# A change to a kernel

A Trainium2 kernel in raw Bass. Each change is traced through the code before it is run; then its result is given, and at the end why.

## The inputs

From the reference program:

~~~python
D_MODEL = 2048
BATCH = 1
SEQ = 256
DEPTH = 1
PLE_DIM = 256
HGRN_HEADS = 8
HGRN_HEAD_DIM = 128
HGRN_WIDTH = HGRN_HEADS * HGRN_HEAD_DIM
HGRN_CHUNK = 64
MOBA_HEADS = 8
MOBA_HEAD_DIM = 128
MOBA_WIDTH = MOBA_HEADS * MOBA_HEAD_DIM
MOBA_BLOCK = 256
MOBA_TOPK = 3
MOBA_QBLOCK = 64
ROPE_THETA = 10000.0
N_GROUPS = 4
EXPERTS_PER_GROUP = 8
N_EXPERTS = N_GROUPS * EXPERTS_PER_GROUP
TOPK_IN_GROUP = 2
D_EXPERT = 512
MOE_ROW_BLOCK = 128
IN_COLS = 4 * HGRN_WIDTH + 3 * MOBA_WIDTH + 2 * D_MODEL
EPS = 1e-6
NEG_INF = -1e30
kernel_name = "hybrid_hgrn2_moba_hmoe_block"
_drawn_inputs = setup_inputs
def setup_inputs(seed: int = 0) -> dict:
    key = jax.random.key(seed)
    ks = jax.random.split(key, 20)
    f32 = jnp.float32
    nrm = lambda k, shape, s: jax.random.normal(k, shape, f32) * s
    gain = lambda k, shape: 1.0 + 0.02 * jax.random.normal(k, shape, f32)
    return {
        "x": nrm(ks[0], (BATCH, SEQ, D_MODEL), 1.0),
        "p": nrm(ks[1], (DEPTH, BATCH, SEQ, PLE_DIM), 1.0),
        "norm_mix_g": gain(ks[2], (DEPTH, D_MODEL)),
        "w_in": nrm(ks[3], (DEPTH, D_MODEL, IN_COLS), D_MODEL ** -0.5),
        "hgrn_lb_raw": nrm(ks[4], (DEPTH + 1, HGRN_WIDTH), 0.5),
        "hgrn_norm_g": gain(ks[5], (DEPTH, HGRN_HEAD_DIM)),
        "w_up_hgrn": nrm(ks[6], (DEPTH, HGRN_WIDTH, D_MODEL), HGRN_WIDTH ** -0.5),
        "w_up_moba": nrm(ks[7], (DEPTH, MOBA_WIDTH, D_MODEL), MOBA_WIDTH ** -0.5),
        "w_out": nrm(ks[8], (DEPTH, D_MODEL, D_MODEL), D_MODEL ** -0.5),
        "norm_ffn_g": gain(ks[9], (DEPTH, D_MODEL)),
        "w_router_group": nrm(ks[10], (DEPTH, D_MODEL, N_GROUPS), D_MODEL ** -0.5),
        "w_router_expert": nrm(ks[11], (DEPTH, D_MODEL, N_EXPERTS), D_MODEL ** -0.5),
        "w_exp_gate": nrm(ks[12], (DEPTH, N_EXPERTS, D_MODEL, D_EXPERT), D_MODEL ** -0.5),
        "w_exp_up": nrm(ks[13], (DEPTH, N_EXPERTS, D_MODEL, D_EXPERT), D_MODEL ** -0.5),
        "w_exp_down": nrm(ks[14], (DEPTH, N_EXPERTS, D_EXPERT, D_MODEL), D_EXPERT ** -0.5),
        "norm_ple_g": gain(ks[15], (DEPTH, D_MODEL)),
        "w_ple_gate": nrm(ks[16], (DEPTH, D_MODEL, D_MODEL), D_MODEL ** -0.5),
        "w_ple_proj": nrm(ks[17], (DEPTH, PLE_DIM, D_MODEL), PLE_DIM ** -0.5),
        "norm_final_g": gain(ks[18], (D_MODEL,)),
    }
def setup_inputs(seed=0):
    import zlib
    import numpy as np
    out = dict(_drawn_inputs(seed))
    spreads = {}
    factors = {'hgrn_norm_g': 3.319, 'norm_ple_g': 49.601, 'norm_final_g': 8.09, 'norm_ffn_g': 2.817}
    for name, (base, spread) in spreads.items():
        noise = np.random.default_rng([zlib.crc32(name.encode()), seed]).standard_normal(out[name].shape)
        drawn = base * np.exp(spread * noise) if base else spread * noise
        out[name] = __import__('jax').numpy.asarray(drawn.astype(out[name].dtype))
    for name, factor in factors.items():
        out[name] = (out[name] * factor).astype(out[name].dtype)
    return out
~~~

## The kernel

This version passes the check below. Parts that the changes do not touch are left out, as marked.

~~~python
from contextlib import ExitStack
import concourse.bass as bass
import numpy as np
from concourse import mybir
F32 = mybir.dt.float32
F32R = mybir.dt.float32r
I32 = mybir.dt.int32
U8 = mybir.dt.uint8
ALU = mybir.AluOpType
ACT = mybir.ActivationFunctionType
AX = mybir.AxisListType
P = 128
TOK = 256
TT = TOK // P
D = 2048
DC = D // P
HEADS = 8
HW = HEADS * P
EXPERTS, GROUPS = 32, 4
PER_GROUP = EXPERTS // GROUPS
FE = 512
FC = FE // P
SLOTS = 2 * TOK
WIN = 64
PLE = 256
EPS = 1e-6
SCALE = float(P) ** -0.5
RING = 3
HALF = 4096
BITE = 1024
PER_HALF = HALF // BITE
BUFS = 4
MAX_PASSES = EXPERTS + SLOTS // WIN
MAX_PAIRS = MAX_PASSES // 2
TIMES = MAX_PASSES + 2
N_IN, N_UP, N_OUT, N_PLE = 22, 8, 4, 4
IN_BITES, UP_BITES = DC // 2, HEADS // 2
FIRST_UP = N_IN * IN_BITES
FIRST_OUT = FIRST_UP + N_UP * UP_BITES
DENSE = FIRST_OUT + N_OUT * IN_BITES
PASS = 24
PAIR = 2 * PASS
assert DENSE % (PER_HALF * RING) == 0 and PASS % (PER_HALF * RING) == 0
DENSE_HALVES, PLE_HALVES = DENSE // PER_HALF, N_PLE * IN_BITES // PER_HALF
U_HF, U_HI, U_HOG, U_MQ, U_MV, U_GA, U_GB, U_UPH, U_UPM, U_OUT, U_END = (
# ... lines 46 to 51 stand in the diff
AT_FOLD_G, AT_FOLD_U, AT_SELT = 12, 20, 16
AT_GATE_OUT, AT_SILU, AT_UP_OUT, AT_HID, AT_SELT_OUT = 11, 16, 19, 24, 21
AT_Y, AT_COMB = 2, 2
LAG = 3
CONSTS = dict(ident=128, rot=128, cos=256, sin=256, causal=128, before=128, ones=128, zeros=64, desc=8, fold=64, times=42)
LEARNED = dict(g_mix=16, g_ffn=16, g_ple=16, g_hgrn=1, lb_raw=16)
def last_bite(block):
    return block * IN_BITES + IN_BITES - 1 if block < N_IN else (
        FIRST_UP + (block - N_IN + 1) * UP_BITES - 1 if block < N_IN + N_UP
        else FIRST_OUT + (block - N_IN - N_UP + 1) * IN_BITES - 1)
def at_rotate(k):
    return last_bite(U_MQ // 2 + k // 2) + 4 + 2 * (k % 2)
def block_ending(g):
    for block in range(N_IN + N_UP + N_OUT):
        if last_bite(block) == g:
            return block
    return None
def columns(table):
    out, at = {}, 0
    for name, n in table.items():
        out[name] = (at, at + n)
        at += n
    return out, at
CONST_AT, N_CONST = columns(CONSTS)
LEARNED_AT, N_LEARNED = columns(LEARNED)
def build_layer(nc, x, pt, halves, ple_proj, learned, router, consts, iota_row, masks, w_gate, w_up,
                w_down, g_final, out):
    projected = nc.dram_tensor("projected", [TT, P, D], F32).ap()
    gate_v = w_gate.rearrange("e (p j) f -> e p (j f)", p=P).rearrange("e p (two f) -> two e p f", two=2)
    up_v = w_up.rearrange("e (p j) f -> e p (j f)", p=P).rearrange("e p (two f) -> two e p f", two=2)
    down_v = w_down.rearrange("e (two c p) d -> two e p c d", two=2, p=P)
    with ExitStack() as ctx:
        def sb(name, shape, dt=F32):
            return ctx.enter_context(nc.sbuf_tensor(name, shape, dt))
        def sem(name):
            return ctx.enter_context(nc.semaphore(name))
# ... lines 88 to 102 left out
        stat = sb("stat", [P, 192])
# ... lines 104 to 132 left out
        XW = SLOTS + WIN
# ... lines 134 to 149 left out
        sel = over("sel", work_at, SLOTS, TT * SLOTS)[:, :].rearrange("p (t s) -> p t s", t=TT)
# ... lines 151 to 156 left out
        iota = work[:, 0:SLOTS]
# ... lines 158 to 171 left out
        EXPERT_OF, SLOT_OF, OFF_OF, PASSES, PAIRS = 0, TIMES, 2 * TIMES, 3 * TIMES, 3 * TIMES + 1
# ... lines 173 to 185 left out
        names = ("sq_done ms_ready root_ready h_ready hT_bank hT_hi_out hT_out rot_ready roped "
                 "fk_sig lvl_ready lvl_done off_copied o_ready osq_done oms_ready oroot_ready on_ready oT_ready "
                 "oh_hi_out oh_done s_ready mx_ready exp_done pn_ready pT_ready pT_out pv_ready om_out om_hi_out "
                 "om_done lb_exp lb_max sum_ready merged_hi_out merged_ready x_again router_in logits_ready "
                 "gexp_in gexp_out wexp_in wexp_out onehot_ready counts_ready sel_ready big_filled "
                 "big_act big_dve padded tab_ready win_hi_out win_ready cols_ready pair_ready selT_ready selT_out gu_out folded "
# ... lines 192 to 194 left out
        block = ctx.enter_context(nc.Block())
# ... lines 196 to 212 left out
        @block.sync
        def _(sp):
# ... lines 215 to 277 left out
            sp.wait_ge(s["win_ready"], passes + 2)
# ... lines 279 to 293 left out
        @block.gpsimd
        def _(pool):
# ... lines 296 to 305 left out
                pool.wait_ge(s["merged_hi_out"], i + 1)
                tt(lo, part, hi.bitcast(F32), ALU.subtract).then_inc(s["merged_ready"], 1)
            def window(a, slot, hi_count):
                src = xg_T[:, :, bass.ds(slot, WIN)]
                copy(win[a][:, :, 0:WIN], src).then_inc(s["win_hi_out"], 1)
                pool.wait_ge(s["win_hi_out"], hi_count)
                tt(wait_taker, ident[0:1, 0:1], ident[0:1, 0:1], ALU.mult).then_inc(s["win_hi_out"], 1)
                tt(win[a][:, :, WIN:P], src, win[a][:, :, 0:WIN].bitcast(F32), ALU.subtract)\
                    .then_inc(s["win_ready"], 1)
            pool.wait_ge(s["h_split"], 4)
            tt(h_lo[:, :], h_tok, h_hi[:, :].bitcast(F32), ALU.subtract).then_inc(s["h_lo_ready"], 1)
            pool.wait_ge(s["big_act"], DC)
            nc.gpsimd.memset(xg_T[:, :, SLOTS:XW], 0.0).then_inc(s["padded"], 1)
            for a in range(2):
                other = rows_of[1 - a]
                nc.gpsimd.memset(hid_hi[a][:, :, other].bitcast(F32), 0.0).then_inc(s["padded"], 1)
                nc.gpsimd.memset(hid_lo[a][:, :, other].bitcast(F32), 0.0).then_inc(s["padded"], 1)
            pool.wait_ge(s["padded"], 5)
            def index(first, n, top):
                return pool.value_load(tab[0:1, bass.ds(n + first, 1)], min_val=0, max_val=top)
            def pair_part(n, count, turned=None):
                slots = [index(SLOT_OF + a, n, SLOTS) for a in range(2)]
                offs = [index(OFF_OF + a, n, WIN) for a in range(2)]
                if turned is not None:
                    pool.wait_ge(s["selT_ready"], turned)
                for a in range(2):
                    copy(sel_cols[:, :, rows_of[a]], selw[:, :, bass.ds(slots[a], WIN)]).then_inc(s["cols_ready"], 1)
                for a in range(2):
                    copy(own[:, rows_of[a]], steps[:, bass.ds(offs[a], WIN)]).then_inc(s["cols_ready"], 1)
                pool.wait_ge(s["cols_ready"], count)
# ... lines 336 to 343 stand in the diff
                for a in range(2):
                    slot = index(SLOT_OF + a + 2, m * 2, SLOTS)
                    pool.wait_ge(bite_used, start + (at[a] + GU))
                    window(a, slot, m * 4 + (2 * a + 3))
                pair_part(m * 2 + 2, m * 4 + 8, m + 1)
            next_pair(0, DENSE, FIRST_AT)
            with pool.Fori(1, pairs) as m:
                next_pair(m, pair_start(m), PAIR_AT)
        @block.scalar
        def _(act):
            count = [0]
            def then(ins):
                count[0] += 1
                ins.then_inc(act_step, 1)
                act.wait_ge(act_step, count[0])
            def squares(n, into, src):
                for t in range(TT):
                    if n == 0:
                        act.wait_ge(x_in[t], 16)
                    nc.scalar.activation(into[:, t * D:(t + 1) * D], src[t], ACT.Square,
                                         accum_out=stat[:, 2 * n + t:2 * n + t + 1]).then_inc(s["sq_done"], 1)
            def root_table():
                nc.scalar.activation(stat[:, 190:191], stat[:, 8:9], ACT.Sqrt)
            def part_squares(v):
                c, t = v // 2, v % 2
                w = slice(512 * c, 512 * (c + 1))
                nc.scalar.activation(squares_of[t][:, w], x_t[t][:, w], ACT.Square,
                                     accum_out=stat[:, 16 + 4 * t + c:17 + 4 * t + c]).then_inc(s["sq_done"], 1)
            def root(n):
                act.wait_ge(s["ms_ready"], n + 1)
                nc.scalar.activation(stat[:, 8 + 2 * n:10 + 2 * n], stat[:, 8 + 2 * n:10 + 2 * n],
# ... lines 375 to 403 left out
            lb = stat[:, 32:48]
# ... lines 405 to 425 left out
                    nc.scalar.activation(mv_tok[:, t * HW + 512 * c:t * HW + 512 * (c + 1)], bank[:, :],
                                         ACT.Copy).then_inc(free, 1)
                elif u < U_UPH:
                    if u == U_GA:
                        act.wait_ge(s["lvl_done"], LEVELS)
                        act.wait_ge(s["off_copied"], 1)
                    if u == U_GB:
                        act.wait_ge(s["s_ready"], 2)
                    dst, base = (gate_a, U_GA) if u < U_GB else (gate_b, U_GB)
                    w = slice(512 * (u - base), 512 * (u - base + 1))
                    nc.scalar.activation(dst[:, w], bank[:, :], ACT.Sigmoid).then_inc(free, 1)
            def softmax(r):
                act.wait_ge(s["mx_ready"], r + 1)
                sm = xtok[:, 1536 * r:1536 * (r + 1)].rearrange("p (h s) -> p h s", h=4)
                for h in range(4):
                    for t, (a, b) in enumerate(((0, 128), (128, 384))):
                        k = 4 * t + h
                        nc.scalar.activation(sm[:, h, a:b], sm[:, h, a:b], ACT.Exp,
                                             bias=stat[:, 112 + k:113 + k], scale=SCALE,
                                             accum_out=stat[:, 120 + k:121 + k]).then_inc(s["exp_done"], 1)
            for g in range(LAG, DENSE + LAG):
                if g >= BUFS:
                    hi_dense(g)
                block = block_ending(g - LAG)
                if block is not None and block < U_UPH // 2:
                    evacuate(2 * block)
                    evacuate(2 * block + 1)
                if block == U_END // 2 - 1:
                    root_table()
                if block is not None and block >= U_OUT // 2:
# ... lines 456 to 462 stand in the diff
                    act.wait_ge(s["lvl_done"], LEVELS)
                    nc.scalar.activation(sc_off, big[:, 0:1024].rearrange("p (h t) -> p h t", h=HEADS),
                                         ACT.Copy).then_inc(s["off_copied"], 1)
                if g == AT_O + LAG:
                    act.wait_ge(s["o_ready"], 1)
                    act.wait_ge(s["roped"], 8)
                    nc.scalar.activation(work[:, :], big[:, :], ACT.Square).then_inc(s["osq_done"], 1)
                if g == AT_O + LAG + 2:
                    act.wait_ge(s["oms_ready"], 1)
                    nc.scalar.activation(stat[:, 48:64], stat[:, 48:64], ACT.Sqrt).then_inc(s["oroot_ready"], 1)
                if g == AT_OT + LAG:
                    act.wait_ge(s["oT_ready"], 1)
                    act.wait_ge(s["lvl_done"], LEVELS)
                    nc.scalar.activation(oh_hi[:, :], big[:, :], ACT.Copy, scale=learnt("g_hgrn"))\
                      .then_inc(s["oh_hi_out"], 1)
                for r, at in enumerate(AT_ATT):
                    if g == at + LAG + 2:
                        softmax(r)
                    if g == at + 20:
                        act.wait_ge(s["pv_ready"], r + 1)
                        nc.scalar.activation(work[:, 1024 * r:1024 * (r + 1)], mid[:, :], ACT.Copy)\
                          .then_inc(s["om_out"], 1)
            root(1)
            def projected_out(v):
                act.wait_ge(s["proj_done"], v + 1)
                if v >= 4:
                    act.wait_ge(proj_saved[v % 4], 16)
                nc.scalar.activation(stage[:, v % 4, :], proj_bank(v), ACT.Copy).then_inc(s["proj_out"], 1)
            projected_out(0)
            projected_out(1)
            act.wait_ge(s["h_ready"], 2 * TT)
            for t in range(TT):
                w = slice(t * D, (t + 1) * D)
                for dst in (h_hi, h_tok):
                    nc.scalar.activation(dst[:, w], x_t[t], ACT.Copy, scale=stat[:, 10 + t:11 + t])\
# ... lines 498 to 509 left out
            for j in range(DC):
# ... lines 511 to 514 left out
                nc.scalar.activation(xg_T[:, j, 0:SLOTS], big[:, 512 * (j % 4):512 * (j % 4 + 1)], ACT.Copy,
# ... lines 516 to 538 left out
            for b in range(LAG, PAIR - DOWN + LAG):
# ... lines 540 to 543 left out
            with act.Fori(1, pairs) as m:
                for b in range(LAG, PAIR + LAG):
# ... lines 546 to 551 left out
            for b in range(LAG, DOWN + LAG + 1):
                hi_later(pairs, b)
                if b == LAG:
# ... lines 555 to 557 left out
            act.wait_ge(s["win_ready"], pairs * 2 + 2)
# ... lines 559 to 569 left out
            for b in range(LAG + 1, N_PLE * IN_BITES + LAG):
                if b < N_PLE * IN_BITES:
                    hi_later(pairs, DOWN + b)
                if (b - LAG) % IN_BITES == 1 and b - LAG > IN_BITES:
                    part_of_x4((b - LAG) // IN_BITES - 1)
                if (b - LAG) % IN_BITES == IN_BITES - 1:
                    for t in range(TT):
                        v = 2 * ((b - LAG) // IN_BITES) + t
                        if t == 0:
                            act.wait_ge(s["p_first"], v // 2 + 1)
                        else:
                            act.wait_ge(bite_used, pair_start(pairs) + (DOWN + b - LAG + 1))
# ... lines 582 to 589 left out
            nc.scalar.activation(times_g[:, D:2 * D], times_g[:, D:2 * D], ACT.Copy, scale=stat[:, 15:16])\
                .then_inc(s["fin_act"], 1)
        @block.vector
        def _(dve):
            count = [0]
            tt, ts, stt = nc.vector.tensor_tensor, nc.vector.tensor_scalar, nc.vector.scalar_tensor_tensor
            def then(ins):
                count[0] += 1
                ins.then_inc(dve_step, 1)
                dve.wait_ge(dve_step, count[0])
            def factors(n):
                parts = n > 0
                dve.wait_ge(s["sq_done"], 8 * n + 2)
                r = stat[:, 8 + 2 * n:10 + 2 * n]
                if parts:
                    then(nc.vector.tensor_reduce(r, stat[:, 16:24].rearrange("p (t c) -> p t c", t=TT), AX.X, ALU.add))
                ts(r, r if parts else stat[:, 0:2], 1.0 / D, EPS, ALU.mult, ALU.add).then_inc(s["ms_ready"], 1)
                dve.wait_ge(s["root_ready"], n + 1)
                if n == 3:
                    nc.vector.reciprocal(r, r).then_inc(s["r_ready"], 1)
                    dve.wait_ge(s["r_ready"], 1)
                    return r
                then(nc.vector.reciprocal(r, r))
# ... lines 613 to 616 left out
            def turned(n, gain):
                for j in range(DC):
                    dve.wait_ge(s["hT_bank"], DC * n + 2 * (j // 2) + 2)
                    q = (j // 2 % 4) * 512 + 256 * (j % 2)
                    ts(hT[:, j, :], big[:, q:q + 256], gain[:, j:j + 1], None, ALU.mult)\
                        .then_inc(s["big_dve"], 1)
            def turned_lo(k, gain):
                for j in range(DC):
                    dve.wait_ge(s["hT_hi_out"], DC * k + 2 * (j // 2) + 2)
                    q = (j // 2 % 4) * 512 + 256 * (j % 2)
                    stt(hT_lo[:, j, :], big[:, q:q + 256], gain[:, j:j + 1], hT_hi[:, j, :].bitcast(F32),
                        ALU.mult, ALU.subtract).then_inc(s["hT_out"], 1)
                    if k == 0 and j in (3, 7):
                        lo_dense(j // 2 - 1)
                        lo_dense(j // 2)
            def lo(slot, quarter, buf, ready):
                at = slice(BITE * buf, BITE * (buf + 1))
                dve.wait_ge(hi_ready, ready)
                tt(bite_lo[:, at], ring[slot][:, BITE * quarter:BITE * (quarter + 1)], bite_hi[:, at].bitcast(F32),
                   ALU.subtract).then_inc(lo_ready, 1)
            def lo_dense(g):
                lo(g // PER_HALF % RING, g % PER_HALF, g % BUFS, g + 1)
            def lo_later(m, b):
                slot, quarter, buf, _, number = later(m, b)
                lo(slot, quarter, buf, number + 1)
            factors(0)
            turned_lo(0, learnt("g_mix"))
            dve.wait_ge(masks_in, 16)
            then(nc.vector.tensor_copy(mask[:, :, :], work[:, 0:7 * P].rearrange("p (n t) -> p n t", n=7)))
            lb = stat[:, 32:48]
            raw = learnt("lb_raw")
# ... lines 648 to 659 stand in the diff
                for h in range(2 * (u - U_HF), 2 * (u - U_HF) + 2):
                    w = slice(TOK * h, TOK * (h + 1))
                    ts(f_T[:, w], f_T[:, w], lbc[:, h:h + 1], lbv[:, h:h + 1], ALU.mult, ALU.add)
                    ins = ts(k_T[:, w], k_T[:, w], lbc[:, h:h + 1], None, ALU.mult)
                then(ins)
            def rope(k):
                raw_u = (mq_T, mk_T)[k // 4][:, 512 * (k % 4):512 * (k % 4 + 1)].rearrange("p (h t) -> p h t", h=2)
                tmp = work[:, 0:512].rearrange("p (h t) -> p h t", h=2)
                wide = lambda n: const(n).unsqueeze(1).broadcast_to([P, 2, TOK])
                dve.wait_ge(s["rot_ready"], k + 1)
                rot_ps = mid[:, 0:512].rearrange("p (h t) -> p h t", h=2)
                then(tt(tmp, rot_ps, wide("sin"), ALU.mult))
                then(tt(raw_u, raw_u, wide("cos"), ALU.mult))
                ins = tt(raw_u, raw_u, tmp, ALU.add)
                ins.then_inc(s["roped"], 1)
                dve.wait_ge(s["roped"], k + 1)
            def level(n):
                dve.wait_ge(s["lvl_done"], n + 1)
                sc = xtok[:, 0:2048].rearrange("p (m t) -> p m t", m=16)
                ps = big[:, :].rearrange("p (m t) -> p m t", m=16)
                if n == 0:
                    then(tt(sc, ps, ident.unsqueeze(1).broadcast_to([P, 16, P]), ALU.mult))
                    tt(q_T, q_T, f_T, ALU.mult).then_inc(s["lvl_ready"], 1)
                    dve.wait_ge(s["lvl_ready"], n + 2)
                    return
                if n < LEVELS - 1:
                    L = 1 << (n - 1)
                    then(nc.vector.copy_predicated(sc, mask[:, n - 1, :].unsqueeze(1).broadcast_to([P, 16, P]), ps))
                    m = HEADS * TOK // (2 * L)
                    two = lambda ap: ap.rearrange("p (m two l) -> p m two l", m=m, two=2)
# ... lines 690 to 696 left out
                    ts(stat[:, 188:189], lbv[:, 0:1], 1.0, None, ALU.mult).then_inc(s["lvl_ready"], 1)
            def hgrn_mean():
                dve.wait_ge(s["osq_done"], 1)
                r = stat[:, 48:64]
                then(nc.vector.tensor_reduce(r, work[:, :].rearrange("p (m v) -> p m v", m=16), AX.X, ALU.add))
                ts(r, r, 1.0 / P, EPS, ALU.mult, ALU.add).then_inc(s["oms_ready"], 1)
            def hgrn_norm():
                r = stat[:, 48:64]
                dve.wait_ge(s["oroot_ready"], 1)
                then(nc.vector.reciprocal(r, r))
# ... lines 707 to 710 left out
            def scores(r):
# ... lines 712 to 715 left out
                tt(sm[:, :, 0:3:2, :], ps[:, :, 0:3:2, :], bias, ALU.add)
                then(nc.vector.tensor_copy(sm[:, :, 1, :], ps[:, :, 1, :]))
                flat = xtok[:, 1536 * r:1536 * (r + 1)].rearrange("p (h s) -> p h s", h=4)
                mx = stat[:, 112:120]
# ... lines 720 to 722 left out
            def probabilities(r):
                flat = xtok[:, 1536 * r:1536 * (r + 1)].rearrange("p (h s) -> p h s", h=4)
                dve.wait_ge(s["exp_done"], 8 * (r + 1))
                rs = stat[:, 120:128]
                then(nc.vector.reciprocal(rs, rs))
                then(tt(flat[:, :, 0:128], flat[:, :, 0:128], rs[:, 0:4].unsqueeze(2).broadcast_to([P, 4, 128]), ALU.mult))
                tt(flat[:, :, 128:384], flat[:, :, 128:384], rs[:, 4:8].unsqueeze(2).broadcast_to([P, 4, 256]),
                   ALU.mult).then_inc(s["pn_ready"], 1)
            def probs_out(r):
                dve.wait_ge(s["pT_ready"], r + 1)
                if r:
                    dve.wait_ge(s["pv_ready"], r)
                nc.vector.tensor_copy(probs_T.rearrange("p (h s) -> p h s", h=4),
                                      big[:, :].rearrange("p (h s) -> p h s", h=4)[:, :, 0:384])\
                    .then_inc(s["pT_out"], 1)
            def gated(u):
                unit_stands(dve, u)
                if u == U_UPH:
                    dve.wait_ge(bank_free[1], U_UPH // 2)
                    dve.wait_ge(bank_free[0], U_UPH // 2)
                w = slice(512 * ((u - U_UPH) % 8), 512 * ((u - U_UPH) % 8 + 1))
                gate = gate_a if u < U_UPM else gate_b
                tt(gate[:, w], gate[:, w], acc[u % 2][:, :], ALU.mult).then_inc(bank_free[u % 2], 1)
                dve.wait_ge(bank_free[u % 2], u // 2 + 1)
                if u >= U_UPM:
                    tt(gate_a[:, w], gate_a[:, w], gate_b[:, w], ALU.add).then_inc(s["sum_ready"], 1)
            def added(u):
                if u == U_OUT:
                    dve.wait_ge(s["x_again"], 16 * TT)
                unit_stands(dve, u)
                c, t = (u - U_OUT) // 2, (u - U_OUT) % 2
                xs = x_t[t][:, 512 * c:512 * (c + 1)]
# ... lines 755 to 760 stand in the diff
                    forget(2 * block + 1)
                    if block == U_HI // 2 - 1:
                        ts(stat[:, 188:189], lbv[:, 0:1], 1.0, None, ALU.mult).then_inc(s["lvl_ready"], 1)
                n, rest = divmod(g - LAG - AT_LEVEL, LEVEL_STEP)
                if rest == 0 and 0 <= n < LEVELS - 1:
                    level(n)
                for k in range(U_MV - U_MQ):
                    if g == at_rotate(k) + 2:
                        rope(k)
                if g == AT_O + LAG + 1:
                    hgrn_mean()
                if g == AT_O + LAG + 3:
                    hgrn_norm()
                if g == AT_OT + LAG + 1:
                    dve.wait_ge(s["oh_hi_out"], 1)
                    stt(oh_lo[:, :], big[:, :], learnt("g_hgrn"), oh_hi[:, :].bitcast(F32), ALU.mult,
                        ALU.subtract).then_inc(s["oh_done"], 1)
                for r, at in enumerate(AT_ATT):
                    if g == at + LAG:
                        scores(r)
                    if g == at + LAG + 5:
                        probabilities(r)
                    if g == at + 14:
                        probs_out(r)
                block = block_ending(g - LAG + 1)
                if block is not None and block >= U_UPH // 2:
                    for u in (2 * block, 2 * block + 1):
                        gated(u) if u < U_OUT else added(u)
            factors(1)
            turned(1, learnt("g_ffn"))
# ... lines 791 to 809 left out
            then(nc.vector.tensor_reduce(pg, ge, AX.X, ALU.add))
            then(nc.vector.reciprocal(pg, pg))
# ... lines 812 to 817 left out
            for t in range(TT):
                then(nc.vector.tensor_reduce(e8[:, t, :], prod[:, t].rearrange("p g i -> p i g"), AX.X, ALU.add))
# ... lines 820 to 823 left out
            then(stt(e8b, oh[0], -1e30, e8, ALU.mult, ALU.add))
# ... lines 825 to 829 left out
            then(ts(w_k[0], we, 1.0, None, ALU.add))
            then(nc.vector.reciprocal(w_k[0], w_k[0]))
# ... lines 832 to 840 left out
            tt(both, OH[0], OH[1], ALU.add).then_inc(s["onehot_ready"], 1)
# ... lines 842 to 845 left out
            then(nc.vector.tensor_tensor_scan(incl, ones[:, 0:EXPERTS], cnt, 0.0, ALU.mult, ALU.add))
            then(tt(slot0, incl, cnt, ALU.subtract))
            then(tt(pos, mid[:, 288:352].rearrange("p (t e) -> p t e", t=TT),
                    slot0.unsqueeze(1).broadcast_to([P, TT, EXPERTS]), ALU.add))
            slot_k = [rt[:, 608 + 2 * k:610 + 2 * k] for k in range(2)]
            tmp = rt[:, 612:676].rearrange("p (t e) -> p t e", t=TT)
            for k in range(2):
                then(tt(tmp, pos, OH[k], ALU.mult))
                then(nc.vector.tensor_reduce(slot_k[k], tmp, AX.X, ALU.add))
# ... lines 855 to 857 left out
            for t in range(TT):
                then(ts(sel[:, t, :], iota, at[t][0], None, ALU.is_equal))
                stt(sel[:, t, :], iota, at[t][1], sel[:, t, :].bitcast(F32), ALU.is_equal, ALU.add)\
                    .then_inc(s["sel_ready"], 1)
            npass, many = rt[:, 676:708], rt[:, 708:740]
            then(ts(npass, cnt, float(WIN), 1.0, ALU.is_gt, ALU.add))
            for m in range(2, TOK // WIN):
                then(stt(npass, cnt, float(WIN * m), npass, ALU.is_gt, ALU.add))
            then(nc.vector.tensor_tensor_scan(many, ones[:, 0:EXPERTS], npass, 0.0, ALU.mult, ALU.add))
            then(tt(npass, many, npass, ALU.subtract))
            a_e, d_e = rt[:, 740:772], rt[:, 772:804]
            then(stt(a_e, npass, -float(WIN), slot0, ALU.mult, ALU.add))
# ... lines 870 to 875 left out
            then(nc.vector.tensor_reduce(e_of, table, AX.X, ALU.add))
            then(ts(e_of, e_of, -1.0, None, ALU.add))
            then(tt(table_2, table, row(cnt), ALU.mult))
            then(nc.vector.tensor_reduce(o_of, table_2, AX.X, ALU.add))
            then(tt(table, table, row(d_e), ALU.mult))
            then(nc.vector.tensor_reduce(s_of, table, AX.X, ALU.add))
            then(stt(s_of, times, float(WIN), s_of, ALU.mult, ALU.add))
            then(tt(o_of, s_of, o_of, ALU.subtract))
            then(ts(o_of, o_of, float(WIN), 0.0, ALU.add, ALU.max))
            then(ts(o_of, o_of, float(WIN), None, ALU.min))
            then(ts(s_of, s_of, float(SLOTS), None, ALU.min))
            then(nc.vector.tensor_copy(tab[0:1, EXPERT_OF:EXPERT_OF + TIMES], e_of))
            then(nc.vector.tensor_copy(tab[0:1, SLOT_OF:SLOT_OF + TIMES], s_of))
            then(nc.vector.tensor_copy(tab[0:1, OFF_OF:OFF_OF + TIMES], o_of))
            then(ts(e_of, times, 2.0, many[0:1, EXPERTS - 1:EXPERTS], ALU.mult, ALU.is_lt))
            then(nc.vector.tensor_reduce(rt[0:1, 936:937], e_of, AX.X, ALU.add))
# ... lines 892 to 894 left out
            dve.wait_ge(s["win0_hi"], 1)
            tt(win[0][:, :, WIN:P], xg_T[:, :, 0:WIN], win[0][:, :, 0:WIN].bitcast(F32), ALU.subtract)\
                .then_inc(s["win_ready"], 1)
            silu_v = silu_g.rearrange("p (c s) -> p c s", c=FC)
            hid_v = hid.rearrange("p (c s) -> p c s", c=FC)
            up_T = mid[:, 512:512 + FC * WIN].rearrange("p (c s) -> p c s", c=FC)
            def hidden(m, a):
                dve.wait_ge(s["folded"], m * 4 + (2 * a + 2))
                dve.wait_ge(s["silu_done"], m * 2 + (a + 1))
                tt(hid_hi[a][:, :, rows_of[a]], silu_v, up_T, ALU.mult).then_inc(s["hid_hi_out"], 1)
                tt(hid_v, silu_v, up_T, ALU.mult).then_inc(s["hid_hi_out"], 1)
                dve.wait_ge(s["hid_hi_out"], m * 4 + (2 * a + 2))
                tt(hid_lo[a][:, :, rows_of[a]], hid_v, hid_hi[a][:, :, rows_of[a]].bitcast(F32),
                   ALU.subtract).then_inc(s["hid_ready"], 1)
            def rows_out(stands):
                dve.wait_ge(bite_used, stands)
                for k in range(2, 4):
                    nc.vector.tensor_copy(y_sb[:, 512 * k:512 * (k + 1)], big[:, 512 * k:512 * (k + 1)])\
                        .then_inc(s["big_dve"], 1)
            def add(m, v):
                dve.wait_ge(s["big_filled"], m * 8 + (DC + v - 7))
                xs = x_t[v % 2][:, 512 * (v // 2):512 * (v // 2 + 1)]
                tt(xs, xs, big[:, 512 * (v % 4):512 * (v % 4 + 1)], ALU.add).then_inc(s["big_dve"], 1)
            def weights_by_slot():
                dve.wait_ge(s["big_act"], DC)
                then(nc.vector.memset(selw[:, :, SLOTS:XW], 0.0))
                for t in range(TT):
                    then(ts(selw[:, t, 0:SLOTS], iota, at[t][0], wt[t][0], ALU.is_equal, ALU.mult))
                    then(ts(sel_cols_2, iota, at[t][1], wt[t][1], ALU.is_equal, ALU.mult))
                    tt(selw[:, t, 0:SLOTS], selw[:, t, 0:SLOTS], sel_cols_2, ALU.add)\
# ... lines 925 to 931 stand in the diff
                        hidden(0, a)
            dve.wait_ge(s["tab_ready"], 1)
            pairs = dve.value_load(tab[0:1, PAIRS:PAIRS + 1], min_val=EXPERTS // 2, max_val=MAX_PAIRS)
            with dve.Fori(1, pairs) as m:
                for b in range(LAG, PAIR + LAG):
                    lo_later(m, b)
                    for a in range(2):
                        if b == PAIR_AT[a] + AT_HID:
                            hidden(m, a)
                    if b == PASS + AT_Y:
                        rows_out(pair_start(m) + PASS)
                    if 0 <= b - (PASS + AT_COMB + LAG) < 8:
                        add(m, b - (PASS + AT_COMB + LAG))
            for b in range(LAG, DOWN + LAG + 1):
                lo_later(pairs, b)
                if b == DOWN + AT_Y:
                    rows_out(pair_start(pairs) + DOWN)
            for v in range(8):
                add(pairs, v)
            factors(2)
            turned_lo(1, learnt("g_ple"))
            for b in range(LAG + 1, N_PLE * IN_BITES + LAG):
                if b < N_PLE * IN_BITES:
                    lo_later(pairs, DOWN + b)
                if (b - LAG) % IN_BITES == IN_BITES - 1:
                    for t in range(TT):
                        n = (b - LAG) // IN_BITES
                        v = 2 * n + t
                        dve.wait_ge(s["p_out_act"], v + 1)
                        if v == 0:
# ... lines 962 to 965 left out
                        tt(xs, xs, sig_p[:, v % 2, :], ALU.add).then_inc(s["p_out"], 1)
# ... lines 967 to 975 left out
        @block.tensor
        def _(pe):
            mm = nc.tensor.matmul
            def turn(n, part=(0, DC)):
                if part[0] == 0:
                    if n == 0:
                        for t in range(TT):
                            pe.wait_ge(x_in[t], 16)
                    pe.wait_ge(s["h_ready"], TT * (n + 1))
                out, before = ("big_dve", 0) if n == 1 else ("hT_out", DC * (n // 2))
                for j in range(*part):
                    if j >= 8:
                        pe.wait_ge(s[out], before + 2 * (j // 2) - 6)
                    for t in range(TT):
                        rows = x_t[t].rearrange("p (c j) -> p j c", j=DC)[:, j, :]
                        q = (j // 2 % 4) * 512 + 256 * (j % 2) + P * t
                        ins = mm(big[:, q:q + P], rows, diag[:, t, :], start=True, stop=True)
                    ins.then_inc(s["hT_bank"], 1)
                    if n == 1 and j % 2 and j > 4:
                        logits(j - 5)
                        logits(j - 4)
# ... lines 997 to 1098 left out
            turn(0, (0, 8))
            g = 0
            for block in range(N_IN + N_UP + N_OUT):
                up = N_IN <= block < N_IN + N_UP
                if block < N_IN:
                    x_hi, x_lo = hT_hi, hT_lo
                elif up:
                    hgrn = block < N_IN + N_UP // 2
                    x_hi, x_lo = [by_head(v[:, :]) for v in ((oh_hi, oh_lo) if hgrn else (om_hi, om_lo))]
                    pe.wait_ge(s["oh_done" if hgrn else "om_done"], 1)
                else:
                    x_hi, x_lo = merged_hi, merged_lo
                tokens_out = block in (4, 5, 6, 7, 12, 13) or block >= N_IN + N_UP
                bites = UP_BITES if up else IN_BITES
                for i in range(bites):
                    pe.wait_ge(lo_ready, g + 1)
                    if block == 0:
                        pe.wait_ge(s["hT_out"], 2 * i + 2)
                    if block == N_IN + N_UP:
                        pe.wait_ge(s["merged_ready"], i + 1)
                    for half in range(2):
                        u = 2 * block + half
                        if i == 0:
                            open_bank(u)
                        for n in range(2):
                            k = 2 * i + n
                            first, last = k == 0, k == 2 * bites - 1
                            if tokens_out:
                                w_hi, w_lo = bite(g % BUFS, n)
                                toks = slice(P * half, P * (half + 1))
                                ins = products(acc[half][:, :], x_hi[:, k, toks], x_lo[:, k, toks], w_hi, w_lo,
                                               first, last)
                            else:
                                for c in range(2):
                                    w_hi, w_lo = bite(g % BUFS, n, 2 * half + c)
                                    ins = products(acc[half][:, TOK * c:TOK * (c + 1)], w_hi, w_lo,
                                                   x_hi[:, k, :], x_lo[:, k, :], first and c == 0, last and c == 0, c == 1)
                        if half:
# ... lines 1137 to 1144 stand in the diff
            assert g == DENSE
            def project(v):
                if v == 2:
                    for b in range(2):
                        pe.wait_ge(bank_free[b], U_END // 2)
                if v >= 4:
                    pe.wait_ge(s["proj_out"], v - 1)
                for k in range(2):
                    ins = mm(proj_bank(v), p_T[:, k, P * (v % 2):P * (v % 2 + 1)],
                             proj_sb[:, k, 512 * (v // 2):512 * (v // 2 + 1)], start=k == 0, stop=k == 1)
                ins.then_inc(s["proj_done"], 1)
            pe.wait_ge(s["proj_in"], 32)
            project(0)
            project(1)
            pe.wait_ge(s["router_in"], 16)
            pe.wait_ge(s["proj_out"], 2)
            turn(1)
            for j in range(DC - 4, DC):
                logits(j)
            for v in range(2, 6):
                project(v)
            pe.wait_ge(s["onehot_ready"], 1)
            both = rt[:, 384:448].rearrange("p (t e) -> p t e", t=TT)
            before = const("before")
            mm(mid[:, 256:288], ones, both[:, 0, :], start=True, stop=False)
            mm(mid[:, 256:288], ones, both[:, 1, :], start=False, stop=True)
            mm(mid[:, 288:320], before, both[:, 0, :], start=True, stop=True)
            mm(mid[:, 320:352], before, both[:, 1, :], start=True, stop=False)
            mm(mid[:, 320:352], ones, both[:, 0, :], start=False, stop=True).then_inc(s["counts_ready"], 1)
            project(6)
# ... lines 1175 to 1215 left out
            def pair(m, start, at, first):
                for a in range(2):
                    for q in range(GU if first and a == 0 else PASS):
                        if q == 0:
                            pe.wait_ge(s["win_ready"], m * 2 + (a + 1))
# ... lines 1221 to 1251 left out
                        if a == 1 and not first and 0 <= q - AT_COMB < 8:
                            combine(m, q - AT_COMB)
            pair(0, DENSE, FIRST_AT, True)
            pe.wait_ge(s["tab_ready"], 1)
            pairs = pe.value_load(tab[0:1, PAIRS:PAIRS + 1], min_val=EXPERTS // 2, max_val=MAX_PAIRS)
            with pe.Fori(1, pairs) as m:
                pair(m, pair_start(m), PAIR_AT, False)
            pe.wait_ge(s["hid_ready"], pairs * 2)
            for b in range(DOWN):
                pe.wait_ge(lo_ready, pair_start(pairs) + (b + 1))
                down(1, b, b % BUFS)
                if b == 0:
                    turn_weights(pairs)
            for v in range(8):
                combine(pairs, v)
            pe.wait_ge(s["big_dve"], pairs * 10 + BIG_DVE)
            turn(2, (0, 8))
            for b in range(N_PLE * IN_BITES):
                i, k2 = b // IN_BITES, 2 * (b % IN_BITES)
                if i == 0:
                    pe.wait_ge(s["hT_out"], DC + k2 + 2)
                pe.wait_ge(lo_ready, pair_start(pairs) + (DOWN + b + 1))
                for t in range(TT):
                    for n in range(2):
                        k = k2 + n
                        if b >= 2 * IN_BITES and k == 0:
                            pe.wait_ge(s["p_out_act"], 2 * i + t - 3)
                        w_hi, w_lo = bite(b % BUFS, n)
                        ins = products(p_bank(2 * i + t), hT_hi[:, k, P * t:P * (t + 1)],
                                       hT_lo[:, k, P * t:P * (t + 1)], w_hi, w_lo, k == 0, k == DC - 1)
                    if t:
# ... lines 1283 to 1290 stand in the diff
    ang = np.arange(TOK, dtype=np.float32)[None, :] * inv.astype(np.float32)[:, None]
    cos = np.concatenate([np.cos(ang), np.cos(ang)], 0)
    sin = np.concatenate([np.sin(ang), np.sin(ang)], 0)
    rot = np.zeros((P, P), np.float32)
    for d in range(half):
        rot[d + half, d] = -1.0
        rot[d, d + half] = 1.0
    i = np.arange(P)
    parts = dict(ident=np.eye(P), rot=rot, cos=cos, sin=sin,
                 causal=np.where(i[None, :] <= i[:, None], 0.0, -1e30),
                 before=(i[:, None] < i[None, :]), ones=np.ones((P, P)),
                 desc=np.tile(np.arange(8, 0, -1), (P, 1)),
                 fold=np.concatenate([np.eye(WIN), np.eye(WIN)], 0),
                 times=np.tile(np.arange(TIMES), (P, 1)), zeros=np.zeros((P, 64)))
    consts = np.concatenate([np.asarray(parts[n], np.float32) for n in CONSTS], 1)
    masks = np.zeros((P, 7, P), np.float32)
    for n in range(7):
        span = i >> n
        masks[:, n, :] = (span[:, None] % 2 == 0) & (span[None, :] == span[:, None] + 1)
    return np.ascontiguousarray(consts), masks.reshape(P, 7 * P), np.arange(SLOTS, dtype=np.float32)[None, :]
def kernel(x, p, norm_mix_g, w_in, hgrn_lb_raw, hgrn_norm_g, w_up_hgrn, w_up_moba, w_out, norm_ffn_g,
           w_router_group, w_router_expert, w_exp_gate, w_exp_up, w_exp_down, norm_ple_g, w_ple_gate,
           w_ple_proj, norm_final_g):
    import concourse.bacc as bacc
    from concourse.bass_utils import run_bass_kernel_spmd
    a = np.asarray
    split = lambda w, n: a(w).reshape(P, 2, 8, n, 512).transpose(3, 1, 0, 2, 4).reshape(2 * n, P, HALF)
    plain = lambda w, k, n: a(w).reshape(k, 8, P, n, 512).transpose(3, 0, 2, 1, 4).reshape(k * n, P, HALF)
    halves = np.concatenate([split(w_in[0], N_IN), plain(w_up_hgrn[0], 1, 4), plain(w_up_moba[0], 1, 4),
                             plain(w_out[0], 2, N_OUT), split(w_ple_gate[0], N_PLE)], 0)
# ... lines 1321 to 1340 left out
~~~

## The check

Each version is built for the chip and then run in the instruction-level simulator with its race detector on. The run must end, and the outputs must be finite and agree with the reference within bounds. A version can fail by a data race, a semaphore race, a deadlock, NaN or inf, wrong values, a read of memory that it has not written, or a refusal by the build. The simulator fills memory that was never written with NaN and refuses most reads of bytes that still belong to an earlier tile.

## Change 1, to the kernel above

~~~diff
--- before.py
+++ after.py
@@ -46,6 +46,7 @@
     4, 8, 12, 16, 24, 28, 36, 44, 52, 60, 68)
 LEVELS = 9
 AT_LEVEL, LEVEL_STEP = 36, 6
+AT_BOUND = 8
 AT_O, AT_OT, AT_ATT = 104, 114, (122, 144)
 GU, DOWN = 16, 8
 FIRST_AT, PAIR_AT = (0, GU), (0, PASS)
@@ -336,8 +337,9 @@
                 tt(sel_pair, sel_cols, own.unsqueeze(1).broadcast_to([P, TT, P]), ALU.mult)\
                     .then_inc(s["pair_ready"], 1)
             pool.wait_ge(s["tab_ready"], 1)
+            pool.wait_ge(s["win_ready"], 1)
+            window(1, index(SLOT_OF + 1, 0, SLOTS), 1)
             pool.wait_ge(s["sel_ready"], 2 * TT)
-            window(1, index(SLOT_OF + 1, 0, SLOTS), 1)
             pair_part(0, 4)
             pairs = pool.value_load(tab[0:1, PAIRS:PAIRS + 1], min_val=EXPERTS // 2, max_val=MAX_PAIRS)
             def next_pair(m, start, at):
@@ -456,7 +458,7 @@
                     for u in (2 * block, 2 * block + 1):
                         act.wait_ge(bank_free[u % 2], u // 2 + 1)
                         part_squares(u - U_OUT)
-                if g == LAG:
+                if g == AT_BOUND:
                     act.wait_ge(s["lb_max"], 1)
                     nc.scalar.activation(lb, lb, ACT.Exp).then_inc(s["lb_exp"], 1)
                 if g == AT_LEVEL + LEVEL_STEP * (LEVELS - 1) + LAG:
@@ -648,12 +650,13 @@
             then(tt(stat[:, 64:72], raw[:, 0:8], raw[:, 8:16], ALU.max))
             then(tt(lb[:, 0:8], raw[:, 0:8], stat[:, 64:72], ALU.subtract))
             tt(lb[:, 8:16], raw[:, 8:16], stat[:, 64:72], ALU.subtract).then_inc(s["lb_max"], 1)
-            dve.wait_ge(s["lb_exp"], 1)
-            then(tt(stat[:, 64:72], lb[:, 0:8], lb[:, 8:16], ALU.add))
-            then(nc.vector.reciprocal(stat[:, 64:72], stat[:, 64:72]))
-            then(tt(stat[:, 72:80], lb[:, 0:8], stat[:, 64:72], ALU.mult))
-            then(tt(stat[:, 80:88], lb[:, 8:16], stat[:, 64:72], ALU.mult))
             lbv, lbc = stat[:, 72:80], stat[:, 80:88]
+            def bound():
+                dve.wait_ge(s["lb_exp"], 1)
+                then(tt(stat[:, 64:72], lb[:, 0:8], lb[:, 8:16], ALU.add))
+                then(nc.vector.reciprocal(stat[:, 64:72], stat[:, 64:72]))
+                then(tt(stat[:, 72:80], lb[:, 0:8], stat[:, 64:72], ALU.mult))
+                then(tt(stat[:, 80:88], lb[:, 8:16], stat[:, 64:72], ALU.mult))
             def forget(u):
                 dve.wait_ge(s["fk_sig"], u - U_HF + 1)
                 dve.wait_ge(bank_free[u % 2], u // 2 + 1)
@@ -755,6 +758,8 @@
                 tt(xs, xs, acc[u % 2][:, :], ALU.add).then_inc(bank_free[u % 2], 1)
             for g in range(LAG + 1, DENSE + LAG):
                 lo_dense(g)
+                if g == AT_BOUND:
+                    bound()
                 block = block_ending(g - LAG)
                 if block is not None and U_HF // 2 <= block < U_HI // 2:
                     forget(2 * block)
@@ -925,7 +930,7 @@
                         .then_inc(s["sel_ready"], 1)
             for b in range(LAG, PAIR - DOWN + LAG):
                 lo_dense(DENSE + b)
-                if b == LAG + 2:
+                if b == 20:
                     weights_by_slot()
                 for a in range(2):
                     if b == FIRST_AT[a] + AT_HID:
@@ -1137,8 +1142,8 @@
                             ins.then_inc(bite_used, 1)
                         elif last:
                             ins.then_inc(first_ready, 1)
-                    if block == 0 and i < 4:
-                        turn(0, (2 * i + 8, 2 * i + 10))
+                    if block == 0 and i < 2:
+                        turn(0, (4 * i + 8, 4 * i + 12))
                     if block < N_IN:
                         extras(g)
                     g += 1
@@ -1283,8 +1288,8 @@
                         ins.then_inc(bite_used, 1)
                     elif k == DC - 1:
                         ins.then_inc(s["p_first"], 1)
-                if b < 4:
-                    turn(2, (2 * b + 8, 2 * b + 10))
+                if b < 2:
+                    turn(2, (4 * b + 8, 4 * b + 12))
 def shape_constants():
     half = P // 2
     inv = 10000.0 ** (-np.arange(half, dtype=np.float32) / half)
~~~

### Trace

1. The diff, hunk by hunk.
 - `AT_BOUND = 8` is a new constant.
 - Pool: `window(1, ..., 1)` moves ahead of `wait_ge(s["sel_ready"], 2 * TT)`, behind a new `wait_ge(s["win_ready"], 1)`. It touches `win[1]`, `xg_T`, `tab`, `wait_taker`, `ident`, `win_hi_out` and `win_ready`.
 - ACT: the Exp on `lb` = `stat[:, 32:48]` moves from g == 3 to g == 8 (`lb_max`, `lb_exp`).
 - DVE: the four operations on `stat[:, 64:88]` go into `bound()`, which is called in the dense loop at g == 8.
 - DVE: `weights_by_slot()` moves from b == 5 to b == 20 (`selw`, `sel_cols_2`, `sel_ready`).
 - PE: `turn(0, ...)` issues j 8..11 after bite 0 and 12..15 after bite 1, where it was two columns after each of four bites (`big` banks 0..3, `hT_bank`, `hT_out`).
 - PE: `turn(2, ...)` gets the same regrouping.

2. Are the bound values computed before their first reader? `lbv` and `lbc` are now only named before `bound()`. Their readers are `forget` and the `stat[:, 188:189]` operations. U_HF is 4, so the first `forget` is for block 2, and last_bite(2) = 2*8+7 = 23. It therefore runs at g = 26. The other printed `lbv` readers run at the end of block 3 (g = 34) and in the levels (g >= 39). The DVE loop covers `range(4, ...)`, so g == 8 does occur, and it occurs once. Each of the four operations is in `then`, which waits on its own increment, so the DVE read-after-write hazard named by the Trainium skill's VectorE page is covered. The values stand 18 trips before their use.

3. Can ACT and DVE block each other at g = 8? `lb_max` is incremented before the DVE loop starts. ACT at g = 8 runs `hi_dense(8)`, which has to wait for an earlier use of buffer 8 % 4 = 0, last held by bite 4. It then waits `lb_max` >= 1 and issues the Exp. DVE does `lo_dense(8)` and then waits `lb_exp`. PE can work on bites 4..7 without either. ACT's first evacuation is block 0 at g = 7+3 = 10, after the Exp. Nothing in this chain comes back to DVE at g = 8. The printed owners of `stat` columns up to then are 0:2, 8:10 and 32:48, and `hgrn_mean` uses 48:64 much later. There is no overlap.

4. Does the regrouped `turn(0)` overwrite unread PSUM? Columns j and j+8 share a place in `big`: q = (j//2 % 4)*512 + 256*(j%2). The guard inside `turn` is still per j: `wait_ge(s[out], before + 2*(j//2) - 6)`. j = 8 and 9 need `hT_out` 2, j = 10 and 11 need 4, j = 12 and 13 need 6, and j = 14 and 15 need 8. `hT_out` counts the DVE read of each column, which waits for ACT's `hT_hi_out` of the same pair. So bank 0 is rewritten only after both columns 0 and 1 are read. Readers wait for whole pairs (`2 * (j // 2) + 2`), so no reader is in a bank while its second half is written.

5. Could those earlier waits deadlock? PE order is now turn 0..7, bite 0, turn 8..11, bite 1, turn 12..15, bite 2.
 - Bite 0 needs `lo_ready` 1. DVE gives it after j = 3, when `hT_out` is 4, so turn 8..11 (at most 4) passes.
 - Bite 1 needs `lo_ready` 2, from the same place.
 - Turn 12..15 needs at most 8, which is DVE's j = 4..7. Those need `hT_hi_out` 8, from `hT_bank` 8, which `turn(0, (0, 8))` gave.
 - Bite 2 needs `lo_ready` 3, which DVE issues after j = 7. DVE's j = 8 needs `hT_bank` 10, already issued.
 - Bite 7 needs `hT_out` 16. All columns are turned by then, and the set 8..16 has no gap.
 ACT's interleaving of the first `hi_dense` calls is left out. Those calls need only the ring, and the `hT` copies for j < 8 need only the first turn, so their order cannot depend on PE's new grouping.

6. `turn(2)`: before = 16*(2//2) = 16, so j = 8 waits 18, j = 10 waits 20, j = 12 waits 22 and j = 14 waits 24. After b = 0 the largest wait is 20 (DVE's j = 3 of k = 1), and after b = 1 it is 24 (j = 7). `turned_lo(1)` has no bites interleaved, and the first four ple bites were split in the loop up to DOWN+LAG. DVE therefore reaches j = 7 from `hT_bank` 40, given by `turn(2, (0, 8))`. No cycle forms.

7. Why was the pool window moved, and does it match the later weights? PE's second pass starts at bite 16 and waits `win_ready` 2. DVE at b = 20 needs `hi` 20, whose buffer needs bite 16 used. With the window still behind `sel_ready` 4 this would be a cycle: PE at 16 waits for pool, pool for DVE at 20, DVE for bite 16. The new placement puts the window before that wait. It needs only `tab_ready` and `win_ready` 1, both incremented by DVE before the pass loop. The cycle is broken.

8. `win_ready` as a semaphore: DVE increments it for `win[0]`, then pool for `win[1]`. Could pool's increment come first and let PE's wait of 1 pass without `win[0]`? Earlier the `sel_ready` wait ordered them. Now `pool.wait_ge(s["win_ready"], 1)` does so, since DVE's is the only increment that can meet it. `win_hi_out`: copy gives 1, the `wait_taker` operation gives 2, and the next window expects 3 (m = 0, a = 0). That agrees.

9. Is `xg_T` complete when the window reads it? Pool has passed `big_act` >= 16 and `padded` >= 5. The increment on the sixteen ACT writes of `xg_T` is left out, but `win_ready` 1 also follows DVE's read of `xg_T` behind `win0_hi`. The slot load needs `tab_ready`, waited just before. Whether `win[1]` lies over memory that `weights_by_slot` still reads or writes cannot be seen. `selw` is live beside `win[1]`, `iota` is in `work`, and the placement of `sel_cols_2` is left out.

10. Who needs `sel_ready` 4? Pool's `pair_part(0, 4)`, giving `pair_ready`. The call `turn_weights(pairs)` at b == 0 of the closing down stage, the bite after GU, suggests that a pair's weights are turned at q = 16 of the next pair's first pass, and pool's `turned` argument m+1 fits. Such a turn cannot happen in the first pass of the first pair, which has only q 0..15. If so, the first consumer is near bite 40+16, far past 20. The exact PE line is left out. Pool's next window waits bite_used DENSE+16 and must be ready at bite 40. After DVE's b = 20 there are about 20 bites left, and PE up to 39 needs nothing more from pool.

11. Does anything overwrite the inputs of `weights_by_slot` between b = 5 and b = 20? On DVE, `hidden(0, 0)` is at b = 24, still later. ACT acts in between: gate out at 11, silu at 16, up out at 19. If `silu_g` or the gate copy lay over `iota` or `sel_cols_2`, this could give wrong values. Those allocations are not printed, so nothing shown supports it. `rows_out` writes `y_sb` only from pair 1. b = 20 is inside `range(3, 43)`, so the call happens once.

12. Weighing: every printed count closes, and the two moves that depend on each other are paired. The riskiest access is pool's early write of `win[1]` and its increment of `win_ready`, ordered by `pool.wait_ge(s["win_ready"], 1)`. The remaining risk is an unseen overlay touched by ACT or pool before DVE's b = 20, which could give wrong values or a data race. The forecast is a pass.

Verdict before the run: it passes the check (chance of passing: 82 in 100).

### Result

The version passed the check.

## Why change 1 passed

A near version failed with a semaphore race:

~~~text
SemaphoreRace: Pool (I-472) increments semaphore 171:win_ready from 1 to 2 and is not ordered after PE (I-9598)'s wait for it >= 1, which can be met by DVE (I-3281) (incremented it to 1) and also by this update: on hardware the wait may pass after either.
~~~

From that version to this one:

~~~diff
--- before.py
+++ after.py
@@ -338,4 +338,5 @@
                     .then_inc(s["pair_ready"], 1)
             pool.wait_ge(s["tab_ready"], 1)
+            pool.wait_ge(s["win_ready"], 1)
             window(1, index(SLOT_OF + 1, 0, SLOTS), 1)
             pool.wait_ge(s["sel_ready"], 2 * TT)
~~~

The riskiest place is `win_ready`, which has two writers at the start. DVE raises it for `win[0]`. Pool's `window(1, ...)` raises it for `win[1]`, and PE waits for `m * 2 + (a + 1)`, so 1 and then 2.

Before the change, Pool first waited for `sel_ready` >= 4. Two of those increments come from `weights_by_slot`, which DVE issues after its `win_ready` update, so DVE's update was ordered first. The change puts the window before that wait.

The near version differs only in lacking `pool.wait_ge(s["win_ready"], 1)`. Its message says that PE's wait for >= 1 can be met by DVE or by Pool's update. PE could then start on `win[0]` before DVE wrote its low half. With the line, Pool cannot increment until DVE's increment has landed, so only DVE's can meet PE's wait.

The window's move is also what permits `b == 20`. DVE's bite 20 needs bite 16 used, and PE at bite 16 waits for `win_ready` 2. A window still behind `sel_ready` would close a cycle (not run).

The passing run covers the simulator only; no chip run is shown.

The trace in hindsight. Step 8 decided it, naming the exact fault of the near version and the closing line; step 7 explains why the window had to move.

Step 3 is false in "The printed owners of `stat` columns up to then are 0:2, 8:10 and 32:48": DVE also writes `stat[:, 64:72]` with the maximum. `bound()` reuses it behind its wait for `lb_exp`, which ACT raises after waiting for `lb_max`, so nothing breaks.

Step 5 is false in "DVE's j = 8 needs `hT_bank` 10": `turned_lo` waits for `hT_hi_out` 10. The ACT link is left out.

Steps 5, 9, 10 and 11 rest partly on left-out lines, step 10 on a guess about `turn_weights`. The pass settles for the simulator the doubts about overlays and about `weights_by_slot` at b = 20.

To carry over. When one of two engines that increment a semaphore is moved ahead of a wait, check whether that wait also kept the two increments in order, and whether a new wait on the first count replaces it.
